# A change to a kernel

A Trainium2 kernel in raw Bass. Each change is traced through the code before it is run; then its result is given, and at the end why.

## The inputs

From the reference program:

~~~python
D_MODEL = 1024
BATCH = 1
SEQ = 512
DEPTH = 2
SSM_WIDTH = D_MODEL // 2
SSM_GROUP = 16
SSM_GROUPS = SSM_WIDTH // SSM_GROUP
SSM_STATE = 64
POOL_WIDTH = D_MODEL // 2
POOL_WINDOWS = (2, 4, 8, 16)
POOL_GROUP = POOL_WIDTH // len(POOL_WINDOWS)
HEAD_DIM = 64
N_HEADS = (D_MODEL // 2) // HEAD_DIM
N_KV_HEADS = 2
GQA_GROUP = N_HEADS // N_KV_HEADS
ATTN_WIDTH = N_HEADS * HEAD_DIM
KV_WIDTH = N_KV_HEADS * HEAD_DIM
BRANCH_WIDTH = D_MODEL // 2
N_BRANCH = 3
CMP_BLOCK = 32
CMP_STRIDE = 16
CMP_HIDDEN = 256
SEL_BLOCK = 64
SEL_TOP = 16
WINDOW = 512
Q_BLOCK = 64
ROPE_THETA = 10000.0
FF_HIDDEN = -(-8 * D_MODEL // (3 * 256)) * 256
DEEPNORM_ALPHA = (2 * DEPTH) ** 0.25
DEEPNORM_BETA = (8 * DEPTH) ** -0.25
LN_EPS = 1e-5
NEG = -1e30
IN_SIZES = (SSM_WIDTH, POOL_WIDTH, ATTN_WIDTH) + (KV_WIDTH,) * 6 + (3 * N_HEADS, N_BRANCH * D_MODEL)
IN_WIDTH = sum(IN_SIZES)
IN_OFFSETS = tuple(sum(IN_SIZES[:i + 1]) for i in range(len(IN_SIZES) - 1))
~~~

The reference program's inputs, by name, type and shape:

~~~text
x: float32 [1, 512, 1024]
positions: int32 [1, 512]
w_in: float32 [2, 1024, 5400]
ssm_a_re: float32 [2, 32, 64]
ssm_a_im: float32 [2, 32, 64]
ssm_log_dt: float32 [2, 32]
ssm_b_re: float32 [2, 32, 64, 16]
ssm_b_im: float32 [2, 32, 64, 16]
ssm_c_re: float32 [2, 32, 16, 64]
ssm_c_im: float32 [2, 32, 16, 64]
ssm_d: float32 [2, 512]
ssm_w_glu: float32 [2, 512, 1024]
pool_w: float32 [2, 4, 128, 128]
pool_scale: float32 [2, 512]
cmp_pos: float32 [2, 2, 32, 64]
cmp_w1: float32 [2, 2, 2048, 256]
cmp_b1: float32 [2, 2, 256]
cmp_w2: float32 [2, 2, 256, 64]
w_branch: float32 [2, 3, 512, 1024]
w_out: float32 [2, 1024, 1024]
ln_g: float32 [2, 2, 1024]
ln_b: float32 [2, 2, 1024]
ffn_w_in: float32 [2, 1024, 5632]
ffn_w_out: float32 [2, 2816, 1024]
~~~

## The kernel

This version passes the check below. Parts that the changes do not touch are left out, as marked.

~~~python
import math
from contextlib import ExitStack
import numpy as np
import concourse.bass as bass
from concourse import mybir
D, S, L, P = 1024, 512, 2, 128
KD = D // P
FF = 2816
KF = FF // P
HD, CH, NCMP, CSTR = 64, 256, 31, 16
NP = 32
SG, SC, SN = 32, 16, 64
# ... lines 13 to 31 left out
OC = OGL + NGL
OO = OC + 2 * NC
OF = OO + NO
OG = OF + NF
NSLAB = OG + NG
ACT_OUTS = OGL
DGL, DC, DF = 0, 8, 40
# ... lines 39 to 53 left out
def build_program(nc, wstream, w1s, smalls, norms, consts, xin, pos, out):
# ... lines 55 to 59 left out
    ADD, SUB, MUL, MAX, MIN = ALU.add, ALU.subtract, ALU.mult, ALU.max, ALU.min
# ... lines 61 to 64 left out
    used = {}
    def place(name, at, shape, dt=f32):
        n = 1
        for d in shape[1:]:
            n *= d
        used[name] = (at, at + n)
        return nc.alloc_sbuf_tensor_at(name, shape, dt, offset=base + 4 * at)
# ... lines 72 to 84 left out
    raw = own("raw", [P, 2, 1024])
    whi = own("whi", [P, 2, 1024], f32r)
    wlo = own("wlo", [P, 2, 1024], f32r)
    big_at = top[0]
# ... lines 89 to 92 left out
    xt = place("xt", xf_at, [P, 4, D])
# ... lines 94 to 101 left out
    ys_at = top[0]
# ... lines 103 to 108 left out
    kv_at = top[0]
# ... lines 110 to 117 left out
    gq = own("gq", [P, 4, 24])
# ... lines 119 to 123 left out
    at = big_at + 8192 + 10 * S
# ... lines 125 to 144 left out
    at = big_at + 4096
# ... lines 146 to 150 left out
    at = xf_at
# ... lines 152 to 156 left out
    at = big_at + 8192
# ... lines 158 to 170 left out
    at = ys_at
# ... lines 172 to 179 left out
    rt1 = place("rt1", big_at + 20480 + 512, [P, S])
    rt2 = place("rt2", big_at + 20480 + 1024, [P, S])
    at = big_at + 12288
# ... lines 183 to 188 left out
    qraw_a = place("qraw_a", big_at + 11776, [P, S])
    qsh_a = place("qsh_a", big_at + 3584, [P, S])
    pc_a = place("pc_a", big_at + 10880, [P, 4, 2, NP])
    qraws = (qraw_a, qraw_b)
    qhi = place("qhi", big_at + 19200, [P, S], f32r)
    qlo = place("qlo", big_at + 19712, [P, S], f32r)
    krh = place("krh", used["sm"][0] + SM["bre"][0], [P, 2, S], f32r)
    krl = place("krl", used["kro"][0], [P, 2, S], f32r)
    qt1 = place("qt1", used["toep"][0] + S, [P, S])
    assert at <= big_at + 20480
    pla = place("pla", xf_at, [P, 4, S])
    plb = place("plb", xf_at + 2048, [P, 4, S])
    gt = place("gt", kv_at, [P, S])
    gv = place("gv", kv_at + 512, [P, S])
# ... lines 203 to 212 stand in the diff
    ctx = ExitStack()
    with ctx:
# ... lines 215 to 220 stand in the diff
        x_in = [sem("x_in_%d" % g) for g in range(4)]
        x_hi, x_ready = sem("x_hi"), sem("x_ready")
        consts_in, small_head_in, small_in = sem("consts_in"), sem("small_head_in"), sem("small_in")
        w1_in = [sem("w1_keys_in"), sem("w1_values_in")]
        rope_arg, rope_done = sem("rope_arg"), sem("rope_done")
        toep_zero = sem("toep_zero")
        qgate_psum, qgate_copied, qgate_tok, qgate_tanh = (sem(n) for n in ("qgate_psum", "qgate_copied", "qgate_tok", "qgate_tanh"))
        k_shifted, krot_done = [sem("k_rope_shifted"), sem("k_cmp_shifted")], sem("krot_done")
        vtok_psum, vtok_ready = sem("vtok_psum"), sem("vtok_ready")
        z_perm, z_ready = sem("z_perm"), sem("z_ready")
        z2_in = [sem("z2_keys_in"), sem("z2_values_in")]
        hid_tok, hid_copied, hid_psum, hid_biased, hid_ready = (
            sem(n) for n in ("hid_tok", "hid_copied", "hid_psum", "hid_biased", "hid_ready"))
        kc_psum, kc_ready = sem("kc_psum"), sem("kc_ready")
        masks_ready = sem("masks_ready")
        gelu_arg, gelu_tanh = sem("gelu_arg"), sem("gelu_tanh")
        dt_ready, angle_ready, sincos_ready = (sem(n) for n in ("dt_ready", "angle_ready", "sincos_ready"))
        lam_ready, eph_ready = (sem(n) for n in ("lam_ready", "eph_ready"))
        u_stored, u8_in = sem("u_stored"), [sem("u8_in_%d" % j) for j in range(4)]
        mats_even_ready, vt_psum, vt_ready, ka_psum, ka_copied, k_stored, k_zeroed = (
            sem(n) for n in ("mats_even_ready", "vt_psum", "vt_ready", "ka_psum", "ka_copied", "k_stored", "k_zeroed"))
        mats_ready = [mats_even_ready, sem("mats_odd_ready")]
        vmat_ready = sem("vmat_ready")
        toep_in = [sem("toep_in_even"), sem("toep_in_odd")]
        x_state_psum, x_state_taken, h_ready, y_psum, y8_ready, yt_psum, yfm_in = (sem(n) for n in ("x_state_psum", "x_state_taken", "h_ready", "y_psum", "y8_ready", "yt_psum", "yfm_in"))
        ygelu_ready, ys_hi, ys_ready = sem("ygelu_ready"), sem("ys_hi"), sem("ys_ready")
        qrot_psum, q_shifted, q_ready = sem("qrot_psum"), sem("q_shifted"), sem("q_ready")
        cs_psum, cs_taken, cs_shift, cs_exp, cs_ready, cs_tpsum, cs_tready = (
            sem(n) for n in ("cs_psum", "cs_taken", "cs_shift", "cs_exp", "cs_ready", "cs_tpsum", "cs_tready"))
        s_psum, s_max, s_exp, s_ratio, p_first, p_second, s_tpsum, pt_first, pt_second, o_psum, o_hi, o_ready = (
            sem(n) for n in ("s_psum", "s_max", "s_exp", "s_ratio", "p_first", "p_second", "s_tpsum", "pt_first", "pt_second", "o_psum", "o_hi", "o_ready"))
        pool_ready, mix_psum, mix_hi_ready, mix_ready = sem("pool_ready"), sem("mix_psum"), sem("mix_hi_ready"), sem("mix_ready")
        glu_tanh, glu_raw, glu_hi, glu_ready = sem("glu_tanh"), sem("glu_raw"), sem("glu_hi"), sem("glu_ready")
        mg_tanh, mg_raw, mg_hi, mg_ready = sem("mg_tanh"), sem("mg_raw"), sem("mg_hi"), sem("mg_ready")
        t_psum, ln_var, ln_sd, ln_scalars, ln_first, ln_second, xt_psum, ln_x = (
            sem(n) for n in ("t_psum", "ln_var", "ln_sd", "ln_scalars", "ln_first", "ln_second", "xt_psum", "ln_x"))
        ff_tanh, ff_raw, ff_hi, ff_ready = sem("ff_tanh"), sem("ff_raw"), sem("ff_hi"), sem("ff_ready")
        x_stored, x_back = sem("x_stored"), sem("x_back")
        out_done = sem("out_done")
# ... lines 260 to 265 stand in the diff
            return (4, 5, 2, 3)[c] if first else c
        def token_view(buf, half, g):
            return buf[:, 2 * half:2 * half + 2, 2 * P * g:2 * P * g + 2 * P].rearrange("p t (m j) -> p m t j", j=P)
        def block_view(buf, half, g):
            return buf[:, 2 * g:2 * g + 2, 2 * P * half:2 * P * half + 2 * P].rearrange("p m (t j) -> p m t j", j=P)
# ... lines 271 to 309 left out
        def _(sp):
            sp.dma_start(raw[:, 0, :], wstream[0, :, :]).then_inc(raw_loaded[0], 16)
            sp.wait_ge(x_hi, 2)
            sp.dma_start(raw[:, 1, :], wstream[1, :, :]).then_inc(raw_loaded[1], 16)
            with sp.Fori(0, L * NSLAB // 2 - 1) as h:
                for s in range(2):
                    sp.wait_ge(lo_ready, h * 2 + (s + 3))
                    sp.dma_start(raw[:, s, :], wstream[ds(h * 2 + (s + 2), 1), :, :].rearrange("a p n -> p (a n)"))\
                        .then_inc(raw_loaded[s], 16)
            for half in range(2):
                for g in range(4):
                    if g % 2 == 0:
                        sp.wait_ge(ln_x, (2 * L - 1) * 8 + 2 * half + g // 2 + 1)
                    else:
                        sp.wait_ge(x_ready, 2 * L * 8 + 2 * half + g // 2 + 1)
                    part = slice(2 * half, 2 * half + 2), slice(2 * P * g, 2 * P * g + 2 * P)
                    sp.dma_start(out[:, part[0], part[1]], xt[:, part[0], part[1]]).then_inc(out_done, 16)
            sp.wait_ge(out_done, 128)
        @block.gpsimd
        def _(pool):
            def wait(signal, value):
                pool.drain()
                pool.wait_ge(signal, value)
                pool.tensor_tensor(carry[:, 0:1], carry[:, 1:2], carry[:, 1:2], ADD)
# ... lines 334 to 342 left out
            wait(x_in[3], 16)
# ... lines 344 to 351 left out
            def cmul(orr, oi, ar, ai, br, bi, t1, t2):
# ... lines 353 to 355 left out
                tt(orr, t1, t2, SUB)
# ... lines 357 to 361 left out
            for l in range(L):
                if l:
                    wait(mix_ready, l * 4 + 1)
                    load_head(l)
                    load_small(l)
                def load_w1():
# ... lines 368 to 374 stand in the diff
                    for t in range(4):
                        pool.dma_start(scr_x[:, t, :], xt[:, t, :]).then_inc(x_stored, 16)
                wait(sincos_ready, l + 1)
                pool.memset(php[:, 0, 0, :], 1.0)
# ... lines 379 to 381 left out
                for w in (1, 2, 4):
                    lo, n = slice(1, w + 1), slice(w + 1, 2 * w + 1)
                    pr, pi = bc(php[:, 0, w, :], 1, w), bc(php[:, 1, w, :], 1, w)
                    cmul(php[:, 0, n, :], php[:, 1, n, :], php[:, 0, lo, :], php[:, 1, lo, :], pr, pi, lam[:, 0, lo, :], lam[:, 1, lo, :])
# ... lines 386 to 388 left out
                if l == 0:
                    wait(slab_done, 4)
# ... lines 391 to 405 left out
                def shift_q(j):
                    slab = first_slab(j - 1)
                    wait(act_out_freed, l * ACT_OUTS + 2 + (slab + 1))
# ... lines 409 to 416 left out
                for t in range(4):
                    wait(slab_done, l * NSLAB + OC + 15 + t + 3)
                    pool.dma_start(xt[:, t, :], (scr_x if l else xin)[:, t, :]).then_inc(x_back, 16)
        @block.tensor
        def _(pe):
            def products(bank, slot, blocks, hi, lo, first=True, last=True):
                for i, (blk, k) in enumerate(blocks):
                    wh = whi[:, slot, blk * P:blk * P + P]
                    wl = wlo[:, slot, blk * P:blk * P + P]
                    pe.matmul(ps[:, bank, :], wh, hi[:, k, :], start=first and i == 0, stop=False)
                    pe.matmul(ps[:, bank, :], wh, lo[:, k, :], start=False, stop=False)
                    m = pe.matmul(ps[:, bank, :], wl, hi[:, k, :], start=False, stop=last and i == len(blocks) - 1)
                return m
            def x_slab(h, c, bank, freed, o):
# ... lines 431 to 442 stand in the diff
                return m
            def residual(n, fh):
                if n % 2 == 0 and fh == 0:
                    pe.wait_ge(x_back, (n // 2 + 1) * 64)
                for t in range(4):
                    for m in range(4):
                        pe.matmul(ps[:, tile_bank(fh, t), P * m:P * m + P], xt[:, t, P * (4 * fh + m):P * (4 * fh + m) + P], ident,
                                  start=m == 0, stop=False, is_transpose=True)
            def token_products(slot, fh, t, k0, hi, lo, last):
                dst = ps[:, tile_bank(fh, t), :]
                for q in range(2):
                    a, b = hi[:, k0 + q, P * t:P * t + P], lo[:, k0 + q, P * t:P * t + P]
                    wh, wl = whi[:, slot, S * q:S * q + S], wlo[:, slot, S * q:S * q + S]
                    pe.matmul(dst, a, wh, start=False, stop=False)
                    pe.matmul(dst, a, wl, start=False, stop=False)
                    m = pe.matmul(dst, b, wh, start=False, stop=last and q == 1)
                return m
            def turn_back(n, half, rt):
                if half == 0 or n == 2 * L - 1:
                    pe.wait_ge(ln_first, n + half + 1)
                pe.wait_ge(ln_second, n * 4 + 2 + 2 * half)
                for g in range(4):
                    for m in range(2):
                        for t in range(2):
                            x = pe.transpose(ps[:, turned_bank(half, g), 2 * P * m + P * t:2 * P * m + P * t + P],
                                             rt[:, 2 * half + t, 2 * P * g + P * m:2 * P * g + P * m + P], ident)
                    x.then_inc(xt_psum, 1)
            def to_tokens(n, at, pairs, hi, lo, freed, taken, each, rt):
                for fh in range(2):
                    if fh:
                        pe.wait_ge(dve_out_freed, freed)
                    residual(n, fh)
                    for s in range(pairs - 2 * fh):
                        c = at + fh * pairs + s
                        pe.wait_ge(lo_ready, c + 3)
                        if fh == 0:
# ... lines 479 to 486 stand in the diff
                    token_products(a % 2, 1, t, k, hi, lo, False)
                pe.wait_ge(lo_ready, b + 3)
                for t in (0, 1):
                    token_products(b % 2, 1, t, k + 2, hi, lo, True).then_inc(t_psum, 1)
                for t in (2, 3):
                    m = token_products(a % 2, 1, t, k, hi, lo, False)
                m.then_inc(slab_done, 1)
                token_products(b % 2, 1, 2, k + 2, hi, lo, True).then_inc(t_psum, 1)
# ... lines 495 to 512 stand in the diff
                ao = l * ACT_OUTS
                do = l * DVE_OUTS
                first_pair(l * 2, l * NSLAB, xt)
                for i in range(2, NA1):
                    x_slab(hl_ + i // 2, i % 2, i % 2, act_out_freed, ao + (i + 1))
                pe.wait_ge(small_in, l * 16 + 16)
                wg = smv("wg", KD, 32)
                for k in range(KD):
                    m = pe.matmul(ps[32 * (k % 4):32 * (k % 4) + 32, 7, :].rearrange("p (t j) -> p t j", j=P), wg[:, k, :],
                                  xt[:, :, P * k:P * k + P], start=k < 4, stop=k >= 4)
# ... lines 523 to 529 left out
                def a2_slab(i):
                    x_slab(hl_ + (OA2 + i - i % 2) // 2, i % 2, i % 2, act_out_freed, ao + OA2 + (i + 1))
# ... lines 532 to 708 left out
                def part_slab(n, k0, k1):
                    if k0 == 0:
                        pe.wait_ge(lo_ready, l * NSLAB + (n + 3))
                        pe.wait_ge(act_out_freed, ao + (n + 2))
                    m = products(6, n % 2, [(k, k) for k in range(k0, k1)], xh, xl, k0 == 0, k1 == KD)
                    if k1 == KD:
                        m.then_inc(slab_done, 1)
# ... lines 716 to 762 left out
                with pe.Fori(0, NGL // 2) as i:
# ... lines 764 to 766 left out
                    for c in range(2):
                        pe.wait_ge(lo_ready, h * 2 + (c + 3))
                        pe.wait_ge(dve_out_freed, do + DGL + i * 4 + (2 * c + 2))
                        products(2 * c, c, four, ysh, ysl)
                        products(2 * c + 1, c, four_up, ysh, ysl).then_inc(slab_done, 1)
                pe.wait_ge(mix_ready, l * 4 + 5)
                pe.wait_ge(dve_out_freed, do + DC + 2)
                for c in range(2 * NC):
                    q, pr = c % 5, c // 5
                    first = do + DC + 8 * pr
# ... lines 777 to 780 left out
                    pe.wait_ge(lo_ready, l * NSLAB + OC + c + 3)
                    if q == 0:
                        pe.wait_ge(mg_tanh, l * 4 + pr + 1)
                    else:
                        pe.wait_ge(dve_out_freed, first + {1: 4, 4: 8}[q])
                    if c == 1:
                        pe.wait_ge(glu_ready, l * 4 + 4)
                    hi, lo = {0: (plh, pll), 1: (glh, gll), 4: (nsh, nsl)}[q]
                    products(bank, c % 2, four, hi, lo)
                    products(bank + 1, c % 2, four_up, hi, lo).then_inc(slab_done, 1)
                to_tokens(l * 2, l * NSLAB + OO, KD // 2, mgh, mgl, do + 4 + DF, mg_ready, lambda s: l * 4 + s + 1, xt)
                first_pair(l * 2 + 1, l * NSLAB + OF, xt)
                for c in (2, 3):
                    x_slab(hl_ + OF // 2, c, c, dve_out_freed, do + DF + (c + 1))
                with pe.Fori(0, NF // 4 - 1) as i:
                    for c in range(4):
                        h = hl_ + OF // 2 + 2 + i * 2
                        x_slab(h, c, c, dve_out_freed, do + DF + 4 + i * 4 + (c + 1))
                to_tokens(l * 2 + 1, l * NSLAB + OG, KF // 2, hh, hl, do + 4 + DVE_OUTS, ff_ready, lambda s: l * KF + 2 * s + 2, xt)
            turn_back(2 * L - 1, 1, xt)
        @block.scalar
        def _(act):
            def split_hi(h, c):
# ... lines 804 to 809 stand in the diff
                pair = slice(2 * half, 2 * half + 2)
                act.wait_ge(ln_var, n * 2 + half + 1)
                act.activation(lnrs[:, pair], lnrs[:, pair], ACT.Sqrt).then_inc(ln_sd, 1)
            def normalized(n, half, rt):
                act.wait_ge(ln_scalars, n * 2 + half + 1)
                for t in (2 * half, 2 * half + 1):
                    for fh in (0, 1) if half and n < 2 * L - 1 else (1,):
                        x = act.activation(rt[:, t, S * fh:S * fh + S], ps[:, tile_bank(fh, t), :], ACT.Identity,
                                           bias=lnnb[:, t:t + 1], scale=lnrs[:, t:t + 1])
                    x.then_inc(ln_second, 1)
            def gained(n, half, g, rt, last):
                if last and g % 2:
                    return
                act.wait_ge(xt_psum, n * 8 + 4 * half + g + 1)
                for m in range(2):
                    at = n % 2 * 16 + 2 * g + m
                    gain, shift = nrm[:, n // 2, at:at + 1], nrm[:, n // 2, at + 8:at + 9]
# ... lines 827 to 843 stand in the diff
            def x_part(buf, q):
                return buf[:, 2 * (q // 2):2 * (q // 2) + 2, 4 * P * (q % 2):4 * P * (q % 2) + 4 * P].rearrange("p t (m j) -> p m t j", j=P)
            def x_blocks(buf, q):
                return buf[:, 4 * (q % 2):4 * (q % 2) + 4, 2 * P * (q // 2):2 * P * (q // 2) + 2 * P].rearrange("p m (t j) -> p m t j", j=P)
            for q in range(4):
                part = slice(2 * (q // 2), 2 * (q // 2) + 2), slice(4 * P * (q % 2), 4 * P * (q % 2) + 4 * P)
                act.dma_start(xt[:, part[0], part[1]], xin[:, part[0], part[1]]).then_inc(x_in[q], 16)
            for q in range(4):
                act.wait_ge(x_in[q], 16)
                act.activation(x_blocks(xh, q), x_part(xt, q), ACT.Copy).then_inc(x_hi, 1)
                if q == 0:
                    split_hi(0, 0)
            split_hi(0, 1)
            for l in range(L):
                hl_ = l * (NSLAB // 2)
                ao = l * ACT_OUTS
# ... lines 860 to 866 stand in the diff
                    for t in range(9):
                        act.activation(rp[:, t, :], st[:, 1, :], ACT.Exp, scale=float(t))
                    act.activation(php[:, 1, 1, :], st[:, 2, :], ACT.Sin)
                    act.activation(php[:, 0, 1, :], st[:, 3, :], ACT.Sin).then_inc(sincos_ready, 1)
# ... lines 871 to 904 left out
                act.activation(gqt[:, :], ps[:, 7, :], ACT.Copy).then_inc(qgate_copied, 1)
# ... lines 906 to 948 left out
                act.activation(gq[:, :, :].rearrange("p t c -> p (t c)"), ps[:, 7, 0:96], ACT.Tanh, scale=0.5).then_inc(qgate_tanh, 1)
# ... lines 950 to 971 left out
                def y_back(b, j, bank):
                    act.wait_ge(yt_psum, b + 1)
                    act.activation(yfm[:, j, :].rearrange("p (h t n) -> p h t n", h=2, t=4),
                                   ps[:, bank, :].rearrange("p (t h n) -> p h t n", h=2, t=4), ACT.Copy).then_inc(yfm_in, 1)
                def b1_split(i):
                    split_hi(hl_ + OB1 // 2, i)
                def u_out(i, n, bank):
                    slab_out(hl_, n)
                    act.activation(upool[:, i, :], ps[:, bank, :], ACT.Copy).then_inc(act_out_freed, 1)
# ... lines 981 to 983 left out
                def query_out(j, n, bank):
                    slab_out(hl_, n)
                    act.activation(att_bufs(j)[0][:, :], ps[:, bank, :], ACT.Copy, scale=SCALE).then_inc(act_out_freed, 1)
# ... lines 987 to 1051 left out
                def heads_out(j):
                    act.wait_ge(o_psum, l * 4 + (j + 1))
                    act.activation(nsh[:, j, :], ps[:, 7, :], ACT.Copy).then_inc(o_hi, 1)
# ... lines 1055 to 1059 left out
                def mix_hi(g):
                    act.wait_ge(mix_psum, l * 4 + (g + 1))
                    act.activation(plh[:, g, :], ps[:, mix_bank(g), :], ACT.Copy, scale=smv("psc")[:, g:g + 1]).then_inc(mix_hi_ready, 1)
                for i in range(32):
# ... lines 1064 to 1067 left out
                    if u < 4:
                        act.activation(probt[:, i % 2, :, 0:w], ps[:, 2, 0:2 * w].rearrange("p (v n) -> p v n", v=2), ACT.Copy).then_inc(pt_first, 1)
                    else:
                        act.activation(probt[:, i % 2, 0, 0:w], ps[:, 2, 0:w], ACT.Copy).then_inc(pt_first, 1)
# ... lines 1072 to 1092 left out
                    if u == 2:
                        act.wait_ge(cs_tpsum, b + 1)
                        act.activation(pct[:, :], ps[0:2 * NP, 3, :], ACT.Copy).then_inc(cs_tready, 1)
# ... lines 1096 to 1106 left out
                with act.Fori(0, NGL // 2) as i:
                    h = hl_ + OGL // 2 + i
                    for c in range(2):
                        split_hi(h, c + 1)
                        slab_out(h, c)
                        act.activation(gt[:, :], ps[:, 2 * c + 1, :], ACT.Tanh, scale=0.5).then_inc(glu_tanh, 1)
                        act.wait_ge(glu_raw, l * 4 + i * 2 + (c + 1))
                        act.activation(glh[:, ds(i * 2 + c, 1), :].rearrange("p a n -> p (a n)"), gv[:, :], ACT.Copy, scale=0.5).then_inc(glu_hi, 1)
                def merged_hi(pr):
                    act.wait_ge(mg_raw, l * 4 + pr + 1)
                    act.activation(mgh[:, 2 * pr:2 * pr + 2, :], acc[:, :, :], ACT.Copy, scale=0.5 / ALPHA).then_inc(mg_hi, 1)
                for c in range(2 * NC):
                    split_hi(hl_ + OC // 2, c + 1)
                    if c % 5 == 3:
                        slab_out(hl_ + OC // 2, c)
                        act.activation(tg2[:, :, :].rearrange("p b n -> p (b n)"), ps[:, 0:2, :].rearrange("p b n -> p (b n)"), ACT.Tanh, scale=0.5)\
                           .then_inc(mg_tanh, 1)
# ... lines 1124 to 1139 stand in the diff
                            act.activation(hh[:, ds(i * 2 + c // 2, 1), :].rearrange("p a n -> p (a n)"), fb[:, c // 2, :], ACT.Copy, scale=0.5 / ALPHA)\
                               .then_inc(ff_hi, 1)
                ff_pairs(hl_ + OF // 2, 0, True)
# ... lines 1143 to 1155 stand in the diff
                return dve.tensor_tensor(o, a, b, op)
            def cmul(orr, oi, ar, ai, br, bi, t1, t2, conj=False, neg_i=False):
                tt(t1, ar, br, MUL)
                tt(t2, ai, bi, MUL)
                dve.drain()
                tt(orr, t1, t2, ADD if conj else SUB)
# ... lines 1162 to 1165 left out
                if neg_i:
                    return dve.scalar_tensor_tensor(oi, t1, -1.0, t2, MUL, SUB)
                return tt(oi, t1, t2, SUB if conj else ADD)
            def cmul4(orr, oi, ar, ai, br, bi, t, conj=False, taken=None):
# ... lines 1170 to 1176 left out
                tt(orr, t[0], t[1], ADD if conj else SUB)
                return tt(oi, t[2], t[3], SUB if conj else ADD)
# ... lines 1179 to 1193 left out
            def first_stats(done):
                dve.wait_ge(slab_done, done)
                for t in range(4):
                    dve.bn_stats(lnst[:, t, 0, :], ps[:, tile_bank(0, t), :])
            def second_stats(n, t, done):
                if t < 3:
                    dve.wait_ge(t_psum, n * 3 + t + 1)
                else:
                    dve.wait_ge(slab_done, done)
                dve.bn_stats(lnst[:, t, 1, :], ps[:, tile_bank(1, t), :])
                dve.drain()
                dve.bn_aggr(lnmv[:, t, :], lnst[:, t, :, :].rearrange("p f s -> p (f s)"))
            def variances(half):
                pair = slice(2 * half, 2 * half + 2)
                dve.drain()
                dve.tensor_scalar(lnrs[:, pair], lnmv[:, pair, 1], EPS / ALPHA ** 2, None, ADD).then_inc(ln_var, 1)
            def scalars(n, half):
                pair = slice(2 * half, 2 * half + 2)
                dve.wait_ge(ln_sd, n * 2 + half + 1)
                dve.reciprocal(lnrs[:, pair], lnrs[:, pair])
                dve.drain()
                dve.scalar_tensor_tensor(lnnb[:, pair], lnmv[:, pair, 0], -1.0, lnrs[:, pair], MUL, MUL).then_inc(ln_scalars, 1)
            def halves(n, half, g, rt, last):
                if last:
                    if g % 2:
                        dve.wait_ge(xt_psum, n * 8 + 4 * half + g + 1)
                        for m in range(2):
                            at = n % 2 * 16 + 2 * g + m
                            src = ps[:, turned_bank(half, g), 2 * P * m:2 * P * m + 2 * P].rearrange("p (t j) -> p t j", j=P)
                            x = dve.tensor_scalar(token_view(rt, half, g)[:, m, :, :], src, nrm[:, n // 2, at:at + 1], nrm[:, n // 2, at + 8:at + 9], MUL, ADD)
                        x.then_inc(x_ready, 1)
                    return
                dve.wait_ge(ln_x, n * 8 + 4 * half + g + 1)
                x, hi = token_view(rt, half, g), block_view(xh, half, g)
# ... lines 1228 to 1251 stand in the diff
                    first_columns(1)
                    halves(n, 0, 3, rt, last)
                else:
                    halves(n, 0, 1, rt, last)
# ... lines 1256 to 1262 stand in the diff
            dve.memset(tiny[:, 1:2], 0.0).then_inc(slab_done, 2)
            dve.memset(tiny[:, 2:3], 0.0).then_inc(act_out_freed, 2)
            dve.memset(tiny[:, 3:4], 0.0).then_inc(dve_out_freed, 4)
            dve.memset(tiny[:, 5:6], 0.0).then_inc(o_ready, 1)
            dve.memset(tiny[:, 6:7], 0.0).then_inc(mix_ready, 1)
# ... lines 1268 to 1284 left out
            for q in range(4):
# ... lines 1286 to 1289 left out
                tt(xl[:, v[0], v[1]].rearrange(four, j=P), x, xh[:, v[0], v[1]].rearrange(four, j=P).bitcast(f32), SUB).then_inc(x_ready, 2)
# ... lines 1291 to 1293 left out
            for l in range(L):
                hl_ = l * (NSLAB // 2)
# ... lines 1296 to 1474 left out
                def query_parts(j):
# ... lines 1476 to 1479 left out
                    tt(qlo[:, :], q[:, :], qhi[:, :].bitcast(f32), SUB).then_inc(q_ready, 1)
# ... lines 1481 to 1489 left out
                def compressed_shift(j):
# ... lines 1491 to 1494 left out
                    tt(pc[:, :, :, :], pc[:, :, :, :], per_column(mc), SUB).then_inc(cs_shift, 1)
# ... lines 1496 to 1512 left out
                def scale(i):
# ... lines 1514 to 1519 left out
                    tt(rat, rat, gq[:, t, 6 * j + 1 + br:6 * j + 5 + br:3], MUL).then_inc(s_ratio, 1)
                    dve.drain()
                    dve.tensor_scalar(prob[:, i % 3, 1, 0:n], prob[:, i % 3, 1, 0:n], rat[:, 1:2], None, MUL).then_inc(p_second, 1)
                def heads_low(j):
                    dve.wait_ge(o_hi, l * 4 + (j + 1))
                    tt(nsl[:, j, :], ps[:, 7, :], nsh[:, j, :].bitcast(f32), SUB).then_inc(o_ready, 1)
# ... lines 1526 to 1536 left out
                def gelu_low(j):
                    dve.wait_ge(ys_hi, l * 4 + (j + 1))
                    dve.scalar_tensor_tensor(ysl[:, j, :].rearrange("p (n t) -> p n t", t=TAP), ygt[:, :].rearrange("p (t n) -> p n t", n=NCH), 0.5,
                                             ysh[:, j, :].rearrange("p (n t) -> p n t", t=TAP).bitcast(f32), MUL, SUB).then_inc(ys_ready, 1)
# ... lines 1541 to 1550 left out
                def pool_sums(k, g):
                    w, src, dst = 1 << k, (upool, pla, plb, pla)[k], (pla, plb, pla, plb)[k]
# ... lines 1553 to 1611 left out
                with dve.Fori(0, NGL // 2) as i:
                    h = hl_ + OGL // 2 + i
                    for c in range(2):
# ... lines 1615 to 1619 left out
                        dve.scalar_tensor_tensor(gll[:, o, :].rearrange("p a n -> p (a n)"), gv[:, :], 0.5,
                                                 glh[:, o, :].rearrange("p a n -> p (a n)").bitcast(f32), MUL, SUB).then_inc(glu_ready, 1)
# ... lines 1622 to 1627 left out
                for c in range(2 * NC):
                    h = hl_ + OC // 2
                    split_lo(h, c + 1)
                    q, pr = c % 5, c // 5
                    flat = "p b n -> p (b n)"
                    if q == 0 and pr:
                        low_parts(pr - 1)
                    if q in (0, 1):
                        dst = (acc, tmp)[q]
                        gate = 2 * pr + 8 * (1 - q)
                        dve.drain()
                        slab_out(h, c)
                        dve.scalar_tensor_tensor(dst[:, :, :].rearrange(flat), gates[:, gate:gate + 2, :].rearrange(flat), 1.0,
                                                 ps[:, 2 * q:2 * q + 2, :].rearrange(flat), ADD, MUL).then_inc(dve_out_freed, 2)
                    if q == 4:
                        slab_out(h, c)
                        dve.wait_ge(mg_tanh, l * 4 + pr + 2)
                        dve.scalar_tensor_tensor(tmp[:, :, :].rearrange(flat), tg2[:, :, :].rearrange(flat), 1.0,
                                                 ps[:, 2:4, :].rearrange(flat), ADD, MUL).then_inc(dve_out_freed, 4)
                    if q in (1, 4):
                        dve.drain()
                        x = tt(acc[:, :, :], acc[:, :, :], tmp[:, :, :], ADD)
# ... lines 1650 to 1664 stand in the diff
                            split_lo(h, c + 1)
                        p = c // 2
                        if c % 2 == 0:
                            dve.wait_ge(ff_tanh, l * KF + i * 2 + (p + 1))
# ... lines 1669 to 1675 stand in the diff
                            dve.scalar_tensor_tensor(hl[:, o, :].rearrange("p a n -> p (a n)"), fb[:, p, :], 0.5 / ALPHA,
                                                     hh[:, o, :].rearrange("p a n -> p (a n)").bitcast(f32), MUL, SUB).then_inc(ff_ready, 1)
                            dve.drain()
                            dve.memset(tiny[:, 0:1], 0.0).then_inc(dve_out_freed, 2)
# ... lines 1680 to 1687 stand in the diff
    heads = np.concatenate([np.r_[h * HD:(h + 1) * HD] for j in range(4) for h in (j, j + 4)])
    stream = np.zeros((L, NSLAB, P, 8, P), f)
    def chunks(w, cols):
        return w[:, cols].reshape(-1, P, len(cols)).transpose(1, 0, 2)
    for l in range(L):
        n = 0
        def put(*parts):
            nonlocal n
            at = 0
            for part in parts:
                stream[l, n, :, at:at + part.shape[1], :] = part
                at += part.shape[1]
            n += 1
        def cols(a):
            return np.arange(a, a + P)
        for a in (1792, 2048, 1536, 1664, 1920, 2176):
            put(chunks(w_in[l], cols(a)))
        for j in range(4):
            put(chunks(w_in[l], cols(P * j)))
# ... lines 1707 to 1724 left out
        for m in range(4):
            put(chunks(v["ssm_w_glu"][l], cols(P * m)), chunks(v["ssm_w_glu"][l], cols(512 + P * m)))
        br = [w_br[l, 0], w_br[l, 1], w_br[l, 2][heads]]
        for m in range(0, 8, 2):
            for b in (1, 0):
                put(chunks(br[b], cols(P * m)), chunks(br[b], cols(P * (m + 1))))
            for c in (0, 1):
                put(chunks(w_in[l], cols(gate0 + P * (16 + m + c))))
            put(chunks(br[2], cols(P * m)), chunks(br[2], cols(P * (m + 1))))
        def by_tokens(w):
            rows = w.reshape(-1, 2, P, 2, 4, P).transpose(3, 0, 2, 1, 4, 5)
            for half in rows:
                for pair in half:
                    put(pair.reshape(P, 8, P))
        by_tokens(v["w_out"][l])
        for i in range(KF):
            put(chunks(v["ffn_w_in"][l], cols(P * i)))
# ... lines 1742 to 1747 stand in the diff
        a, b = SM[name]
        sm[:, :, a:b] = x.reshape(L, P, b - a)
    def by_state(x):
        return np.moveaxis(x.reshape(L, GP, 2 * SN, *x.shape[3:]), 1, 2)
    fill("are", by_state(v["ssm_a_re"]))
    fill("aim", by_state(v["ssm_a_im"]))
    fill("ldt", by_state(np.broadcast_to(v["ssm_log_dt"][:, :, None], (L, SG, SN))))
# ... lines 1755 to 1758 left out
    dsk = np.zeros((L, P, SG), f)
    dsk[:, 0:SC, :] = v["ssm_d"].reshape(L, SG, SC).transpose(0, 2, 1)
    fill("dsk", dsk)
    fill("psc", v["pool_scale"].reshape(L, 4, P).transpose(0, 2, 1))
    fill("b1", v["cmp_b1"].reshape(L, 4, P).transpose(0, 2, 1))
    g24 = [2304 + b * 8 + kv * 4 + j for j in range(4) for kv in range(2) for b in range(3)]
    wg = np.zeros((L, P, KD, 32), f)
    wg[:, :, :, 0:24] = v["w_in"][:, :, g24].reshape(L, KD, P, 24).transpose(0, 2, 1, 3)
    fill("wg", wg)
    fill("wpool", v["pool_w"].transpose(0, 2, 1, 3))
    fill("w2", v["cmp_w2"].reshape(L, 4, P, HD).transpose(0, 2, 1, 3))
# ... lines 1770 to 1814 left out
~~~

## The check

Each version is built for the chip and then run in the instruction-level simulator with its race detector on. The run must end, and the outputs must be finite and agree with the reference within bounds. A version can fail by a data race, a semaphore race, a deadlock, NaN or inf, wrong values, a read of memory that it has not written, or a refusal by the build. The simulator fills memory that was never written with NaN and refuses most reads of bytes that still belong to an earlier tile.

## Change 1, to the kernel above

~~~diff
--- before.py
+++ after.py
@@ -203,10 +203,16 @@
     acc = place("acc", kv_at, [P, 2, S])
     tmp = place("tmp", kv_at + 1024, [P, 2, S])
     tg2 = place("tg2", big_at + 20480, [P, 2, S])
-    lnst = place("lnst", kv_at + 1024, [P, 4, 2, 6])
-    lnmv = place("lnmv", kv_at + 1024 + 48, [P, 4, 2])
-    lnrs = place("lnrs", kv_at + 1024 + 56, [P, 4])
-    lnnb = place("lnnb", kv_at + 1024 + 64, [P, 4])
+    gq_at = used["gq"][0]
+    lnst = place("lnst", gq_at, [P, 4, 2, 6])
+    lnmv = place("lnmv", gq_at + 48, [P, 4, 2])
+    lnrs = place("lnrs", gq_at + 56, [P, 4])
+    lnnb = place("lnnb", gq_at + 64, [P, 4])
+    next_hi, next_lo = [], []
+    for at in ([big_at + 16384 + 1024 * i for i in range(4)], [kv_at, kv_at + 1024, kv_at + 2048, ys_at + 3072]):
+        k = len(next_hi)
+        next_hi.append([place("next_hi%d%d" % (k, i), at[i], [P, 1024], f32r) for i in range(2)])
+        next_lo.append([place("next_lo%d%d" % (k, i), at[2 + i], [P, 1024], f32r) for i in range(2)])
     ft = place("ft", ys_at, [P, 2, S])
     fa = place("fa", ys_at + 1024, [P, 2, S])
     fb = place("fb", ys_at + 2048, [P, 2, S])
@@ -215,6 +221,7 @@
         ps = ctx.enter_context(nc.psum_tensor("ps", [P, 8, S], f32))
         def sem(name):
             return ctx.enter_context(nc.semaphore(name))
+        pair_done = sem("pair_done")
         raw_loaded = [sem("raw_loaded_even"), sem("raw_loaded_odd")]
         hi_ready, lo_ready, slab_done = sem("hi_ready"), sem("lo_ready"), sem("slab_done")
         act_out_freed, dve_out_freed = sem("act_out_freed"), sem("dve_out_freed")
@@ -260,6 +267,8 @@
         block = ctx.enter_context(nc.Block())
         def tile_bank(fh, t):
             return 4 + t if fh == 0 else t
+        def split_early(n):
+            return n < 2 * L - 1
         def turned_bank(half, g):
             return (4, 5, 0, 1)[g] if half == 0 else (6, 7, 2, 3)[g]
         def f_bank(first, c):
@@ -368,7 +377,7 @@
                     for j in range(2):
                         pool.dma_start(w1[:, j, :], w1s[ds(l * 2 + j, 1), :, :].rearrange("a p n -> p (a n)")).then_inc(w1_in[j], 16)
                 if l:
-                    wait(slab_done, l * NSLAB + 2)
+                    wait(slab_done, l * NSLAB + 4)
                     load_w1()
                 if l:
                     wait(ln_x, l * 16)
@@ -431,12 +440,13 @@
                 pe.wait_ge(lo_ready, h * 2 + (c + 3))
                 pe.wait_ge(freed, o)
                 products(bank, c % 2, [(k, k) for k in range(KD)], xh, xl).then_inc(slab_done, 1)
-            def x_quarter(n, half, g, x_before):
+            def x_quarter(n, c, half, g):
                 cols = slice(2 * P * half, 2 * P * half + 2 * P)
-                dst = ps[:, 4 + n % 2, cols]
-                pe.wait_ge(x_ready, x_before + 4 * half + g + 1)
+                dst = ps[:, 4 + c, cols]
+                hi, lo = (next_hi[(n - 1) % 2][c], next_lo[(n - 1) % 2][c]) if n else (whi[:, c, :], wlo[:, c, :])
+                pe.wait_ge(x_ready, n * 8 + 4 * half + g + 1)
                 for k in (2 * g, 2 * g + 1):
-                    wh, wl = whi[:, n % 2, k * P:k * P + P], wlo[:, n % 2, k * P:k * P + P]
+                    wh, wl = hi[:, k * P:k * P + P], lo[:, k * P:k * P + P]
                     pe.matmul(dst, wh, xh[:, k, cols], start=k == 0, stop=False)
                     pe.matmul(dst, wh, xl[:, k, cols], start=False, stop=False)
                     m = pe.matmul(dst, wl, xh[:, k, cols], start=False, stop=k == KD - 1)
@@ -479,8 +489,9 @@
                             pe.wait_ge(taken, each(s))
                         for t in range(4):
                             m = token_products(c % 2, fh, t, 2 * s, hi, lo, fh == 0 and s == pairs - 1)
-                        m.then_inc(slab_done, 1)
-                a, b = at + 2 * pairs - 2, at + 2 * pairs - 1
+                        m.then_inc(slab_done, 3 if split_early(n) and fh and s == pairs - 3 else 1)
+                a = at + 2 * pairs - (0 if split_early(n) else 2)
+                b = a + 1
                 k = 2 * pairs - 4
                 pe.wait_ge(lo_ready, a + 3)
                 for t in (0, 1):
@@ -495,18 +506,27 @@
                 turn_back(n, 0, rt)
                 token_products(b % 2, 1, 3, k + 2, hi, lo, True).then_inc(slab_done, 1)
             def first_pair(n, at, rt):
-                pe.wait_ge(lo_ready, at + 3)
+                if n == 0:
+                    for c in range(2):
+                        pe.wait_ge(lo_ready, c + 3)
+                        for g in range(4):
+                            x_quarter(n, c, 0, g)
+                    for c in range(2):
+                        for g in range(4):
+                            m = x_quarter(n, c, 1, g)
+                        m.then_inc(slab_done, 1)
+                    return
+                pe.wait_ge(lo_ready, at + 2)
                 for g in range(4):
-                    x_quarter(at, 0, g, n * 8)
-                if n:
-                    turn_back(n - 1, 1, rt)
-                pe.wait_ge(lo_ready, at + 4)
+                    if g == 3:
+                        turn_back(n - 1, 1, rt)
+                    for c in range(2):
+                        x_quarter(n, c, 0, g)
                 for g in range(4):
-                    x_quarter(at + 1, 0, g, n * 8)
-                for c in range(2):
-                    for g in range(4):
-                        m = x_quarter(at + c, 1, g, n * 8)
-                    m.then_inc(slab_done, 1)
+                    for c in range(2):
+                        m = x_quarter(n, c, 1, g)
+                        if g == 3:
+                            m.then_inc(pair_done, 1)
             ident = cnv("ident")
             for l in range(L):
                 hl_ = l * (NSLAB // 2)
@@ -804,6 +824,22 @@
                 act.wait_ge(raw_loaded[c % 2], (h + (c // 2 + 1)) * 16)
                 act.wait_ge(slab_done, h * 2 + (c + 1))
                 act.activation(whi[:, c % 2, :], raw[:, c % 2, :], ACT.Copy).then_inc(hi_ready, 1)
+            def split_hi_next(n, c, i):
+                act.wait_ge(raw_loaded[c % 2], (c // 2 + 1) * 16)
+                act.activation(next_hi[n % 2][i][:, :], raw[:, c % 2, :], ACT.Copy).then_inc(hi_ready, 1)
+            def split_hi_last(c):
+                act.wait_ge(raw_loaded[c % 2], (c // 2 + 1) * 16)
+                act.wait_ge(slab_done, c - 1)
+                act.activation(whi[:, c % 2, :], raw[:, c % 2, :], ACT.Copy).then_inc(hi_ready, 1)
+            def out_stage_split(n, at, c, pairs):
+                if not split_early(n) or c < 2 * pairs - 2:
+                    split_hi(0, at + c)
+                else:
+                    split_hi_next(n, at + c, c - (2 * pairs - 2))
+            def out_stage_last(n, at, pairs):
+                if split_early(n):
+                    split_hi_last(at + 2 * pairs)
+                    split_hi_last(at + 2 * pairs + 1)
             def slab_out(h, c):
                 act.wait_ge(slab_done, h * 2 + (c + 3))
             def deviations(n, half):
@@ -827,17 +863,13 @@
                     src = ps[:, turned_bank(half, g), 2 * P * m:2 * P * m + 2 * P].rearrange("p (t j) -> p t j", j=P)
                     x = act.activation(token_view(rt, half, g)[:, m, :, :], src, ACT.Identity, bias=shift, scale=gain)
                 x.then_inc(ln_x, 1)
-            def ln_part(n, next_slab, rt):
+            def ln_part(n, rt):
                 last = n == 2 * L - 1
                 deviations(n, 0)
                 normalized(n, 0, rt)
-                if not last:
-                    split_hi(0, next_slab)
                 for g in range(4):
                     gained(n, 0, g, rt, last)
                 deviations(n, 1)
-                if not last:
-                    split_hi(0, next_slab + 1)
                 normalized(n, 1, rt)
                 for g in range(4):
                     gained(n, 1, g, rt, last)
@@ -860,7 +892,10 @@
                 def a1_split(i):
                     split_hi(hl_ + i // 2, i % 2 + 1)
                 def a1_out(i):
-                    slab_out(hl_ + i // 2, i % 2)
+                    if l and i < 2:
+                        act.wait_ge(pair_done, l * 4 + i - 1)
+                    else:
+                        slab_out(hl_ + i // 2, i % 2)
                     act.activation(pa[:, i, :], ps[:, i % 2 if i > 1 else 4 + i, :], ACT.Copy).then_inc(act_out_freed, 1)
                 def first_powers():
                     act.wait_ge(angle_ready, l + 1)
@@ -1124,16 +1159,20 @@
                     if c % 5 == 0 and c:
                         merged_hi(c // 5 - 1)
                 for c in range(1, NO):
-                    split_hi(0, l * NSLAB + OO + c)
+                    out_stage_split(l * 2, l * NSLAB + OO, c, KD // 2)
                     if c == 1:
                         merged_hi(3)
-                ln_part(l * 2, l * NSLAB + OF, xt)
+                out_stage_last(l * 2, l * NSLAB + OO, KD // 2)
+                ln_part(l * 2, xt)
                 def ff_pairs(h, i, first):
                     for c in range(4):
                         if not (first and c == 0):
                             split_hi(h, c + 1)
                         if c % 2 == 0:
-                            slab_out(h, c)
+                            if first and c == 0:
+                                act.wait_ge(pair_done, l * 4 + 1)
+                            else:
+                                slab_out(h, c)
                             act.activation(ft[:, c // 2, :], ps[:, f_bank(first, c), :], ACT.Tanh, scale=0.5).then_inc(ff_tanh, 1)
                         else:
                             act.wait_ge(ff_raw, l * KF + i * 2 + (c // 2 + 1))
@@ -1143,13 +1182,17 @@
                 with act.Fori(0, NF // 4 - 1) as i:
                     ff_pairs(hl_ + OF // 2 + 2 + i * 2, i + 1, False)
                 for c in range(1, NG):
-                    split_hi(0, l * NSLAB + OG + c)
-                ln_part(l * 2 + 1, (l + 1) * NSLAB, xt)
+                    out_stage_split(l * 2 + 1, l * NSLAB + OG, c, KF // 2)
+                out_stage_last(l * 2 + 1, l * NSLAB + OG, KF // 2)
+                ln_part(l * 2 + 1, xt)
         @block.vector
         def _(dve):
             def split_lo(h, c):
                 dve.wait_ge(hi_ready, h * 2 + (c + 1))
                 dve.tensor_tensor(wlo[:, c % 2, :], raw[:, c % 2, :], whi[:, c % 2, :].bitcast(f32), SUB).then_inc(lo_ready, 1)
+            def split_lo_next(n, c, i):
+                dve.wait_ge(hi_ready, c + 1)
+                dve.tensor_tensor(next_lo[n % 2][i][:, :], raw[:, c % 2, :], next_hi[n % 2][i][:, :].bitcast(f32), SUB).then_inc(lo_ready, 1)
             def slab_out(h, c):
                 dve.wait_ge(slab_done, h * 2 + (c + 3))
             def tt(o, a, b, op):
@@ -1228,24 +1271,22 @@
                 dve.tensor_copy(hi, x)
                 dve.drain()
                 tt(block_view(xl, half, g), x, hi.bitcast(f32), SUB).then_inc(x_ready, 1)
-            def ln_part(n, next_slab, rt):
+            def ln_part(n, done, rt):
                 def first_columns(half):
                     for t in (2 * half, 2 * half + 1):
                         x = dve.tensor_scalar(rt[:, t, 0:S], ps[:, tile_bank(0, t), :], lnmv[:, t, 0:1], lnrs[:, t:t + 1], SUB, MUL)
                     x.then_inc(ln_first, 1)
                 last = n == 2 * L - 1
-                second_stats(n, 0, next_slab + 2)
-                second_stats(n, 1, next_slab + 2)
+                second_stats(n, 0, done)
+                second_stats(n, 1, done)
                 variances(0)
                 scalars(n, 0)
                 first_columns(0)
-                second_stats(n, 2, next_slab + 2)
-                if not last:
-                    split_lo(0, next_slab)
+                second_stats(n, 2, done)
                 halves(n, 0, 0, rt, last)
                 if last:
                     halves(n, 0, 1, rt, last)
-                second_stats(n, 3, next_slab + 2)
+                second_stats(n, 3, done)
                 variances(1)
                 if last:
                     scalars(n, 1)
@@ -1256,7 +1297,6 @@
                     scalars(n, 1)
                     for g in (2, 3):
                         halves(n, 0, g, rt, last)
-                    split_lo(0, next_slab + 1)
                 for g in range(4):
                     halves(n, 1, g, rt, last)
             dve.memset(tiny[:, 0:1], 0.0).then_inc(lo_ready, 2)
@@ -1650,15 +1690,21 @@
                         dve.drain()
                     if q == 4:
                         x.then_inc(mg_raw, 1)
-                def stage(at, pairs, last_low=False):
+                def stage(n, at, pairs):
                     for c in range(1, 2 * pairs):
                         if c == pairs + 1:
                             first_stats(at + pairs + 2)
-                        split_lo(0, at + c)
-                        if c == 1 and last_low:
+                        if split_early(n) and c > 2 * pairs - 3:
+                            split_lo_next(n, at + c, c - (2 * pairs - 2))
+                        else:
+                            split_lo(0, at + c)
+                        if c == 1 and n % 2 == 0:
                             low_parts(3)
-                stage(l * NSLAB + OO, KD // 2, True)
-                ln_part(l * 2, l * NSLAB + OF, xt)
+                    if split_early(n):
+                        split_lo(0, at + 2 * pairs)
+                        split_lo(0, at + 2 * pairs + 1)
+                stage(l * 2, l * NSLAB + OO, KD // 2)
+                ln_part(l * 2, l * NSLAB + OF + 4, xt)
                 def ff_pairs(h, i, first):
                     for c in range(4):
                         if not (first and c == 0):
@@ -1669,7 +1715,10 @@
                             dve.scalar_tensor_tensor(fa[:, p, :], ft[:, p, :], 1.0, ps[:, f_bank(first, c), :], ADD, MUL)
                         else:
                             dve.drain()
-                            slab_out(h, c)
+                            if first and c == 1:
+                                dve.wait_ge(pair_done, l * 4 + 2)
+                            else:
+                                slab_out(h, c)
                             tt(fb[:, p, :], fa[:, p, :], ps[:, f_bank(first, c), :], MUL).then_inc(ff_raw, 1)
                             dve.wait_ge(ff_hi, l * KF + i * 2 + (p + 1))
                             o = ds(i * 2 + p, 1)
@@ -1680,8 +1729,8 @@
                 ff_pairs(hl_ + OF // 2, 0, True)
                 with dve.Fori(0, NF // 4 - 1) as i:
                     ff_pairs(hl_ + OF // 2 + 2 + i * 2, i + 1, False)
-                stage(l * NSLAB + OG, KF // 2)
-                ln_part(l * 2 + 1, (l + 1) * NSLAB, xt)
+                stage(l * 2 + 1, l * NSLAB + OG, KF // 2)
+                ln_part(l * 2 + 1, (l + 1) * NSLAB + (4 if split_early(l * 2 + 1) else 2), xt)
 def packed(v):
     f = np.float32
     w_in, w_br = v["w_in"], v["w_branch"]
@@ -1742,6 +1791,9 @@
             put(chunks(v["ffn_w_in"][l], cols(FF + P * i)))
         by_tokens(v["ffn_w_out"][l])
         assert n == NSLAB
+    flat = stream.reshape(L * NSLAB, P, 8, P)
+    for at in [l * NSLAB + OF for l in range(L)] + [l * NSLAB for l in range(1, L)]:
+        flat[at - 2:at + 2] = flat[[at, at + 1, at - 2, at - 1]]
     w1s = v["cmp_w1"].reshape(L * 2, 16, P, CH).transpose(0, 2, 1, 3).reshape(L * 2, P, 16 * CH)
     sm = np.zeros((L, P, NSM), f)
     def fill(name, x):
~~~

### Trace

1. The hunks in order.
- Placement: `lnst`/`lnmv`/`lnrs`/`lnnb` move from `kv_at + 1024` into `gq`. New `next_hi`/`next_lo`: set 0 at `big_at + 16384..20480`, set 1 at `kv_at`, `+1024`, `+2048`, `ys_at + 3072`.
- A new semaphore `pair_done` and helper `split_early(n)`.
- Pool: `load_w1` waits for `slab_done` +4 instead of +2.
- PE: `x_quarter` takes its weights from `next_*` for n > 0. `to_tokens` gives one increment of 3 and moves a, b up by two. `first_pair` interleaves banks 4 and 5 and signals `pair_done`.
- ACT: new splits, `ln_part` without splits, and `a1_out` and the first FF output wait for `pair_done`.
- DVE: `split_lo_next`, a new `stage`, new `done` values, and `pair_done` in `ff_pairs`.
- Host: `packed` swaps two slab pairs at three boundaries.

2. Stream order. The swap puts the next stage's pair at positions T-2, T-1 and the out stage's last pair at T, T+1, where T = at + 2*pairs. The boundaries are `l * NSLAB + OF` for both layers and `NSLAB`, which match n = 0, 2 and 1. `split_early` is true for exactly those n. The order agrees.

3. `slab_done`. Slab c finished means value c+3. For `KD // 2` = 4, T = at+8. The fh=1 loop has s = 0, 1, and s == pairs-3 == 1 is slab T-3, whose normal value is T. The increment of 3 gives T+2. Slab a = T then gives T+3 and slab b = T+1 gives T+4. `ln_part(..., OF + 4)` asks for T+4, and n = 1 likewise. For n = 3 `done` is +2, with no jump. Next, slab T+2 gives T+5, which is what `slab_out` expects. With 11 pairs, s == 8 is the last of 9 trips, and the same sums hold.

4. Can whi slots be overwritten too soon? `split_hi_last(T)` waits for `slab_done` >= T-1, which is slab T-4, the last user of that slot since T-2 went to `next_hi`. `split_hi_last(T+1)` waits for T, slab T-3. Both are correct. `split_lo` follows through `hi_ready` c+1. After that, `split_hi` of T+2 waits for T+3, which is slab a done.

5. Raw buffers and deadlock. The sync queue loads slab c once `lo_ready` reaches c+1, the value at which slab c-2 has been split. DVE splits T-2, T-1, T, T+1 in sequence, and PE needs only slabs up to T-3 before ACT may split T+1. DVE's wait inside `first_stats(at + pairs + 2)` is met by the fh=0 slabs. PE's tail then waits for a+3 and b+3, and ln work begins afterwards on every engine. No cycle appears.

6. `pair_done` values. n = 1 gives 1, 2; n = 2 gives 3, 4; n = 3 gives 5, 6. `a1_out` at l=1 waits for 3 and 4. The FF waits are `l * 4 + 1` and `l * 4 + 2`: 1, 2 and then 5, 6. All match.

7. Producers of the new buffers. `first_pair(n)` reads `next_hi[(n - 1) % 2]`, written by ACT for stage n-1 with `n % 2`, and `lo_ready` >= at+2 covers both lo parts. They are written before they are read. Set 1 in `kv_at` spans `kv_at..+3072`; tmp and acc are finished by the FF out stage. `gt`/`gv` were used by the GLU earlier. What else occupies `big_at + 16384` during the w_out stage is in lines left out, so no conclusion is drawn. The statistics need 68 words and `gq` has 96.

8. PSUM in `first_pair`. `turned_bank(0, g)` is (4, 5, 0, 1): `turn_back(n - 1, 0)` left transposed x for g=0 in bank 4, g=1 in bank 5. ACT `gained(n - 1, 0, g)` reads these banks and then increments `ln_x`. DVE `halves` waits for that `ln_x` and increments `x_ready`.
The old code wrote bank 4 for g = 0..3 first. Its first write to bank 5 came after x_ready n*8+4, so after all four gained reads.
The new code runs `for g: for c in range(2): x_quarter(n, c, 0, g)`. Take n=1: at g=0, c=0 PE waits for `x_ready` >= 9 and writes bank 4, whose read is over. At g=0, c=1 it waits for the same 9 and writes `ps[:, 5, 0:256]` with start=True.

9. Is ACT's read of bank 5 ordered before that write? x_ready 9 comes from `halves(0, 0, 0)`, which waits for `ln_x` >= 1 only, that is `gained(0, 0, 0)`. The read of bank 5 is in `gained(0, 0, 1)`, which comes after ln_x 1 on ACT's queue. Its completion gives ln_x 2, and DVE waits for that only in `halves(n, 0, 1)`, after `second_stats(n, 3, done)`, giving x_ready 10. The other PE waits between are `lo_ready` >= at+2, already met in `to_tokens`, and nothing on `ln_x`. PE's last work in `to_tokens`, slab b into bank 3, waits for nothing from ACT.
Could the wait in DVE before x_ready 9 imply it? `second_stats(n, 2)` depends on PE alone, and `scalars(n, 0)` on an earlier ACT instruction. So no path exists from the bank 5 read to the matmul. The bytes overlap too: `gained` reads columns 0..511 of bank 5 and the matmul writes 0..255.
The Trainium skill's PSUM page also says that a TensorE write and a ScalarE read of one bank and quadrant at the same time are a collision, so even disjoint columns would need an order.

10. The remaining banks. For g=2 and 3, x comes from banks 0 and 1, which `first_pair` does not write. `turn_back(n - 1, 1)` writes 6, 7, 2, 3 after `ln_second`, as before. Within banks 4 and 5, half 1 starts after half 0 closes, so clearing the written-bits does no harm. At n=0 each bank starts without a turned tile, so the hazard belongs to n = 1, 2, 3.

11. Forecast. The counters, slab order and slot reuse agree. The fault is the write to bank 5 at g=0, c=1, with only x_ready n*8+1 behind it, against ACT's read for g=1. The missing edge is there on every schedule. The simulated timing may well let the read end first, which would keep the values right, but a detector that follows semaphores should report a data race on PSUM first.

Verdict before the run: it fails with a data race (chance of passing: 8 in 100).

### Result

The version failed with a data race.

~~~text
PsumBankConflict: PSUM bank conflict (core 0): PE WRITE(ps) and the earlier Activation READ(ps) both use PSUM bank 5, partitions 0-31, and nothing orders them: the earlier instruction is Activation instruction #401 and engine PE is only synchronized with Activation instructions through #399.
Prior Instruction I-9491 : ACT Activation out=[dt.float32@xt_57_set+384:[[4096, 128], [1024, 2], [1, 128]]] in=[dt.float32@ps_set+2816:[[4096, 128], [1, 256]], dt.float32@nrm_76_set+11:[[64, 128], [1, 1]], dt.float32@nrm_76_set+3:[[64, 128], [1, 1]], 0] func=ActivationFunctionType.Identity  update:S[ln_x]++1
Current Instruction I-3720 :  PE Matmult wait:S[x_ready]>=9 out=[dt.float32@ps_set+2560:[[4096, 128], [1, 256]]] in=[dt.float32r@xh_49_set:[[4096, 128], [1, 256]], dt.float32r@next_hi01_152_set:[[1024, 128], [1, 128]]] start_tensor_calc=True stop_tensor_calc=False tile_size=(128, 128) tile_position=(0, 0) 
~~~

## Trying a fix

Step 9 found it: the matmul into `ps_set+2560`, released by `x_ready` 9, is n=1, g=0, c=1; Activation #401 is the second read of `gained(0, 0, 1)` in bank 5, while PE knows only #399. The repair must order that read before bank 5's first write.

~~~diff
--- before.py
+++ after.py
@@ -522,4 +522,6 @@
                         turn_back(n - 1, 1, rt)
                     for c in range(2):
+                        if g == 0 and c == 1:
+                            pe.wait_ge(ln_x, (n - 1) * 8 + 2)
                         x_quarter(n, c, 0, g)
                 for g in range(4):
~~~

`ln_x` reaches `(n - 1) * 8 + 2` when `gained(n - 1, 0, 1)` completes, so for n = 1, 2, 3 bank 5 is written after its last read. Only ACT raises `ln_x` and it needs just the finished `turn_back(n - 1, 0)`, so no cycle arises. The interleaving and `pair_done` stay. The remaining risk is a second fault hidden behind this one: `next_hi` and `next_lo` share space with tiles in left-out lines, notably around `kv_at`. Chance of passing: 76 in 100.

The patched version passed the check.

The run confirms that this one wait closes the conflict in the simulator; the patched version was not run on a chip. It cures the fault and keeps the interleaving. What it gives up is the start of bank 5's first quarter before the g=1 read ends. Bank 4 already has its order from `x_ready`. The try's "share space with tiles in left-out lines" guessed at those lines; printed ones place `acc`, `tmp`, `gt` and `gv` there.

## Why change 1 failed

The rule that decides the case is that two engines using one PSUM bank in the same 32-partition quadrant need an order between them, even at disjoint columns. It comes from the message and from the Trainium skill's PSUM page. Before the change, all four half-0 quarters of bank 4 preceded bank 5's first write, so `x_ready` n*8+4 protected it.

On a chip (not run) the same unordered pair can raise `PSUM_COLLISION` and corrupt the read, by that page.

The trace in hindsight. The forecast was right, and step 9 decided it. The message names the m=1 read, whose columns do not overlap the write; the overlap that step 9 states holds for m=0.

The recounts of `slab_done` in step 3, of `pair_done` in step 6 and of the 68 of 96 words in step 7 agree with the code. Step 7 left open what lies at `big_at + 16384..20480` and put it all in left-out lines; printed lines place `qhi` and `qlo` in that range, at `big_at + 19200` and `big_at + 19712`, and other placements there may be left out. The patched version passed with the placement unchanged, which settles that doubt for the simulator only.

To carry over. When matmuls into several PSUM banks are interleaved, take the first write to each bank and check that a wait before it orders it after every earlier access by another engine to that bank in the same 32-partition quadrants, even at other columns.
